# A change to a kernel

A Trainium2 kernel in Tile for eight cores. Each change is traced through the code before it is run; then its result is given, and at the end why.

## The inputs

From the reference program:

~~~python
D_MODEL = 1024
BATCH = 1
SEQ = 512
DEPTH = 2
HEAD_DIM = 64
Q_BLOCK = 128
SCALE = HEAD_DIM ** -0.5
A_HEADS = 4
B_HEADS = 6
C_HEADS = 6
D_PAIRS = ((128, 1), (512, 4), (2048, 16))
D_GROUPS = len(D_PAIRS)
D_HEADS_PER_GROUP = 2
D_HEADS = D_GROUPS * D_HEADS_PER_GROUP
N_BRANCH = 4
FFN_HIDDEN = 2816
REL_BUCKETS = 32
REL_MAX_DIST = 128
REL_HEADS = A_HEADS + D_HEADS
RMS_EPS = 1e-6
NEG_INF = -1e30
IN_SPLITS = (
    A_HEADS * 2 * HEAD_DIM, A_HEADS * 2 * HEAD_DIM, A_HEADS * 2 * HEAD_DIM,
    B_HEADS * HEAD_DIM, B_HEADS * HEAD_DIM, B_HEADS * HEAD_DIM,
    C_HEADS * HEAD_DIM, C_HEADS * HEAD_DIM, C_HEADS * HEAD_DIM, C_HEADS,
    D_HEADS * HEAD_DIM, D_HEADS * HEAD_DIM, D_HEADS * HEAD_DIM,
    N_BRANCH * D_MODEL,
)
D_IN = sum(IN_SPLITS)
BRANCH_WIDTHS = (A_HEADS * 2 * HEAD_DIM, B_HEADS * HEAD_DIM, C_HEADS * HEAD_DIM, D_HEADS_PER_GROUP * HEAD_DIM)
kernel_name = 'hybrid_gated_parallel_mixers'
_drawn_inputs = setup_float32
def setup_float32(seed: int = 0) -> dict:
    key = jax.random.key(0)
    ks = iter(jax.random.split(key, 32))
    L, D = DEPTH, D_MODEL
    def nrm(shape, scale):
        return jax.random.normal(next(ks), shape, jnp.float32) * scale
    def gain(shape):
        return 1.0 + nrm(shape, 0.02)
    return {
        'x': nrm((BATCH, SEQ, D), 1.0),
        'rel_table': nrm((REL_BUCKETS, REL_HEADS), 0.2),
        'ffn1_norm': gain((L, D)),
        'ffn1_w_in': nrm((L, D, 2 * FFN_HIDDEN), D ** -0.5),
        'ffn1_w_out': nrm((L, FFN_HIDDEN, D), FFN_HIDDEN ** -0.5),
        'mix_norm': gain((L, D)),
        'w_in': nrm((L, D, D_IN), D ** -0.5),
        'gate_bias': nrm((L, N_BRANCH * D), 0.02),
        'forget_bias': 2.0 + nrm((L, C_HEADS), 0.1),
        'a_q_norm': gain((L, HEAD_DIM)),
        'a_k_norm': gain((L, HEAD_DIM)),
        'a_lambda': nrm((L, 4, HEAD_DIM), 0.1),
        'a_subln': gain((L, 2 * HEAD_DIM)),
        'c_q_norm': gain((L, HEAD_DIM)),
        'c_k_norm': gain((L, HEAD_DIM)),
        'd_q_norm': gain((L, HEAD_DIM)),
        'd_k_norm': gain((L, HEAD_DIM)),
        'w_branch': jnp.concatenate([nrm((L, w, D), w ** -0.5) for w in BRANCH_WIDTHS], axis=1),
        'w_out': nrm((L, D, D), D ** -0.5),
        'ffn2_norm': gain((L, D)),
        'ffn2_w_in': nrm((L, D, 2 * FFN_HIDDEN), D ** -0.5),
        'ffn2_w_out': nrm((L, FFN_HIDDEN, D), FFN_HIDDEN ** -0.5),
    }
def setup_float32(seed=0):
    import zlib
    import numpy as np
    out = dict(_drawn_inputs(seed))
    spreads = {}
    factors = {'ffn1_norm': 4.053,
     'gate_bias': 8.0,
     'forget_bias': 32.288,
     'a_q_norm': 5.078,
     'a_k_norm': 4.835,
     'a_subln': 16.699,
     'c_q_norm': 8.0,
     'c_k_norm': 8.0,
     'd_q_norm': 8.0,
     'd_k_norm': 8.0,
     'ffn2_norm': 5.795}
    for name, (base, spread) in spreads.items():
        noise = np.random.default_rng([zlib.crc32(name.encode()), seed]).standard_normal(out[name].shape)
        drawn = base * np.exp(spread * noise) if base else spread * noise
        out[name] = __import__('jax').numpy.asarray(drawn.astype(out[name].dtype))
    for name, factor in factors.items():
        out[name] = (out[name] * factor).astype(out[name].dtype)
    return out
def setup_inputs():
    return {k: jnp.asarray(v).astype(jnp.bfloat16) for k, v in setup_float32(0).items()}
~~~

## The kernel

This version passes the check below. Parts that the changes do not touch are left out, as marked.

~~~python
import math
import numpy as np
import ml_dtypes
import concourse.bass as bass
from concourse import mybir
BF = mybir.dt.bfloat16
F16 = mybir.dt.float16
F32 = mybir.dt.float32
ACT = mybir.ActivationFunctionType
ALU = mybir.AluOpType
AX = mybir.AxisListType
GROUPS = [list(range(8))]
# ... lines 13 to 15 left out
CLAMP = -44.0
# ... lines 17 to 30 left out
def _consts():
# ... lines 32 to 36 left out
    ones = np.ones((128, 128), np.float32)
# ... lines 38 to 41 left out
    tri = -(i[:, None] >= i[None, :]).astype(np.float32)
    cb = np.concatenate([eye, anti, anti64, ones, blk, cmask, sneg], 1).astype(ml_dtypes.bfloat16)
    ch = np.concatenate([eye, smul, tri, -ones], 1).astype(np.float16)
    n1 = 511 - np.arange(768)
    n2 = 4 * (127 - np.arange(192))
    nn = np.concatenate([n1, n2])
    oh = (np.arange(32)[:, None] == _bucket(np.maximum(nn, 0))[None, :]).astype(ml_dtypes.bfloat16)
    mk = np.zeros((10, 960), np.float32)
# ... lines 50 to 54 left out
def kernel(tc, ins, outs):
    nc = tc.nc
    L = 2
# ... lines 58 to 62 left out
    oh_d = nc.inline_tensor(oh_np, name="koh")
    mk_d = nc.inline_tensor(mk_np, name="kmk")
    pid = nc.sync.partition_id()
    pa, pe_ = pid // 2, pid % 2
    ph, pr = pid // 4, pid % 4
    pb = (pid * 3) // 4
# ... lines 69 to 71 left out
    with ExitStack() as st:
        wp = st.enter_context(tc.sbuf_pool(name="wts", bufs=1))
        wf = st.enter_context(tc.sbuf_pool(name="wf", bufs=2))
        cp = st.enter_context(tc.sbuf_pool(name="cst", bufs=1))
        kv = st.enter_context(tc.sbuf_pool(name="kv", bufs=1))
        big = st.enter_context(tc.sbuf_pool(name="big", bufs=1))
        wk = st.enter_context(tc.sbuf_pool(name="wk", bufs=1))
        mm = st.enter_context(tc.psum_pool(name="mm", bufs=4))
        dp = st.enter_context(tc.tile_pool(name="dp", bufs=1, space=bass.MemoryType.DRAM))
        nc.scalar.preload_act_table_set("natural_log_exp_and_others")
        def PS(c):
            return mm.tile([128, 512], F32, name=f"ps{c}")
# ... lines 84 to 86 left out
        cb = cp.tile([128, cb_np.shape[1]], BF, name="cb")
        nc.sync.dma_start(out=cb[:], in_=cb_d[:, :])
        ident, anti, anti64 = cb[:, 0:128], cb[:, 128:256], cb[:, 256:320]
        ones, blk = cb[:, 320:448], cb[:, 448:576]
        cmask, sneg = cb[:, 576:704], cb[:, 704:832]
        ch = cp.tile([128, ch_np.shape[1]], F16, name="ch")
        nc.sync.dma_start(out=ch[:], in_=ch_d[:, :])
        identh, smul, tri, mones = ch[:, 0:128], ch[:, 128:256], ch[:, 256:384], ch[:, 384:512]
# ... lines 95 to 116 stand in the diff
        def load_mix(l):
            wi = ins["w_in"][l].rearrange("(k p) f -> p k f", p=128)
            t = wp.tile([128, 8, 1408], BF, name=f"wm{l}", tag="wm")
            def ld(dst, n, off):
                wload(out=t[:, :, dst:dst + n], in_=wi[:, :, bass.ds(off, n)])
            ld(0, 128, pa * 128)
            ld(128, 128, pa * 128 + 512)
            ld(256, 64, pb * 64 + 2688)
            ld(320, 64, pb * 64 + 1536)
            ld(384, 64, pb * 64 + 3072)
            ld(448, 64, pb * 64 + 1920)
            ld(512, 64, ph * 64 + 4230)
            ld(576, 1, pb + 3840)
            for g in range(3):
                ld(640 + 64 * g, 64, ph * 64 + 3846 + 128 * g)
                if g:
                    ld(768 + 64 * g, 64, ph * 64 + 4230 + 128 * g)
            ld(960, 128, pa * 128 + 1024)
            ld(1088, 64, pb * 64 + 2304)
            ld(1152, 64, pb * 64 + 3456)
            for g in range(3):
                ld(1216 + 64 * g, 64, ph * 64 + 4614 + 128 * g)
            gt = wp.tile([128, 8, 512], BF, name=f"wg{l}", tag="wg")
            for b in range(4):
                wload(out=gt[:, :, 128 * b:128 * b + 128],
                                  in_=wi[:, :, bass.ds(pid * 128 + 4998 + 1024 * b, 128)])
            wb = ins["w_branch"][l]
            wA = wp.tile([128, 4, 128], BF, name=f"wA{l}", tag="wA")
            wload(out=wA[:], in_=wb[0:512, bass.ds(pid * 128, 128)].rearrange("(a p) f -> p a f", p=128))
            wBC = wp.tile([128, 6, 128], BF, name=f"wBC{l}", tag="wBC")
            wload(out=wBC[0:64], in_=wb[512:896, bass.ds(pid * 128, 128)].rearrange("(a p) f -> p a f", p=64))
            wload(out=wBC[64:128], in_=wb[896:1280, bass.ds(pid * 128, 128)].rearrange("(a p) f -> p a f", p=64))
            wD = wp.tile([64, 2, 128], BF, name=f"wD{l}", tag="wD")
            wload(out=wD[:], in_=wb[1280:1408, bass.ds(pid * 128, 128)].rearrange("(a p) f -> p a f", p=64))
# ... lines 151 to 180 stand in the diff
        for c in range(2):
            nc.gpsimd.memset(pays[c][64:128, 384:448], 0.0)
        eps = cp.tile([128, 1], F32, name="eps")
# ... lines 184 to 189 stand in the diff
            nc.tensor.matmul(xps[:, 64 * k:64 * k + 64], lhsT=xin[:, 128 * k:128 * k + 128], rhs=ident[0:64, 0:64],
                             start=True, stop=True)
        for c in range(2):
            nc.vector.tensor_copy(xo[c][:], xps[:].rearrange("p (k c t) -> p k c t", k=8, c=2)[:, :, c, :])
        colps = PS(1)
        nc.tensor.matmul(colps[:, 0:48], lhsT=stf[:, :], rhs=ident[0:48, 0:48], start=True, stop=True)
        colf = cp.tile([128, 48], F32, name="colf")
        nc.vector.tensor_copy(colf[:], colps[:, 0:48])
        lam_init = [0.8 - 0.6 * math.exp(-0.3 * l) for l in range(L)]
        def setup_late():
            colp2 = PS(0)
            nc.tensor.matmul(colp2[:, 0:32], lhsT=stg[:, :], rhs=ident[0:32, 0:32], start=True, stop=True)
            col = cp.tile([128, 32], F32, name="col")
            nc.vector.tensor_copy(col[:], colp2[:, 0:32])
            for cq in (10, 14, 18):
                nc.vector.tensor_scalar(col[:, cq:cq + 2], col[:, cq:cq + 2], 0.125, None, op0=ALU.mult)
            for l in range(L):
                nc.vector.tensor_scalar(col[:, 8 + l:9 + l], col[:, 8 + l:9 + l], 1.0 - lam_init[l], None, op0=ALU.mult)
            fb = cp.tile([128, 2], F32, name="fb")
            nc.vector.tensor_copy(fb[64:65, :], fbt[64:65, :])
            lp = cp.tile([128, L, 2, 64], F32, name="lp")
            for l in range(L):
                lv = lamt[:, l, :, :].rearrange("p (a b) d -> p a b d", b=2)
                nc.vector.tensor_tensor(lp[:, l], lv[:, :, 0, :], lv[:, :, 1, :], op=ALU.mult)
            ls = cp.tile([128, 2 * L], F32, name="ls")
            nc.vector.tensor_reduce(ls[:], lp[:].rearrange("p l a d -> p (l a) d"), axis=AX.X, op=ALU.add)
            nc.scalar.activation(ls[:], ls[:], ACT.Exp)
            nlam = cp.tile([128, L], F32, name="nlam")
            for l in range(L):
                nc.vector.tensor_tensor(nlam[:, l:l + 1], ls[:, 2 * l + 1:2 * l + 2], ls[:, 2 * l:2 * l + 1], op=ALU.subtract)
                nc.vector.tensor_scalar(nlam[:, l:l + 1], nlam[:, l:l + 1], -lam_init[l], None, op0=ALU.add)
            bv = wk.tile([10, 960], BF, name="bv", tag="G0")
            for o, n in ((0, 512), (512, 448)):
                bps = PS(0)
                nc.tensor.matmul(bps[0:10, 0:n], lhsT=tbl[:, :], rhs=oh[:, o:o + n], start=True, stop=True)
                nc.vector.tensor_tensor(bv[:, o:o + n], bps[0:10, 0:n], mk[:, o:o + n], op=ALU.add)
            bd = dp.tile([10, 960], BF, name="bd")
            nc.sync.dma_start(out=bd[:], in_=bv[:])
            BA = cp.tile([128, 512], BF, name="BA")
            BD0 = cp.tile([64, 384], BF, name="BD0")
            BD12 = cp.tile([64, 2, 128], BF, name="BD12")
            def toep(dst, off, ap):
                src = bd[:]
                nc.sync.dma_start(out=dst, in_=bass.AP(src.tensor, src.offset + off, ap))
            toep(BA[:], pa * 960 + (1 - pe_), [[2, 128], [1, 512]])
            toep(BD0[:], (ph + 4) * 960 + (131 - pr), [[4, 64], [1, 384]])
            toep(BD12[:, 0, :], (ph + 6) * 960 + 768, [[1, 64], [1, 128]])
            toep(BD12[:, 1, :], (ph + 8) * 960 + 768, [[1, 64], [1, 128]])
            return nlam, BA, BD0, BD12, col, fb
        def allgather(out, in_, c):
            with tc.collective(replica_groups=GROUPS, shared_outs=[out], sems=1, stream=f"s{c}") as cc:
# ... lines 241 to 243 left out
        def alltoall(out, in_, c):
            with tc.collective(replica_groups=GROUPS, shared_outs=[out], sems=1, stream=f"s{c}") as cc:
# ... lines 246 to 248 left out
        def rstd(dst, ps, n, np_=128, base=0):
            nc.scalar.activation(dst, ps, ACT.Ln, bias=eps[base:base + np_, :], scale=1.0 / n)
            nc.scalar.activation(dst, dst, ACT.Exp, scale=-0.5)
        def TF(c):
            return wk.tile([128, 512], F32, name=f"tf{c}", bufs=4)
        def TH(c, dt=F16):
            return wk.tile([128, 512], dt, name=f"th{c}" if dt == F16 else f"tb{c}", tag=f"th{c}", bufs=6)
        def SM(c, shape, dt, name):
            return wk.tile(shape, dt, name=f"{name}{c}", bufs=1)
        def norm_gather(c, g0):
            with tc.high_priority(HP):
                sq = TH(c, BF)
                nc.scalar.activation(sq[:, 0:256], xo[c][:].rearrange("p k t -> p (k t)"), ACT.Square)
                ps = PS(c)
                for k in range(8):
                    nc.tensor.matmul(ps[:, 0:T8], lhsT=ones, rhs=sq[:, T8 * k:T8 * k + T8], start=(k == 0), stop=(k == 7))
                xg = SM(c, [128, 8, T8], F32, "xg")
                nc.vector.tensor_tensor(xg[:], xo[c][:], colf[:, g0:g0 + 8].unsqueeze(2).broadcast_to([128, 8, T8]), op=ALU.mult)
                r = SM(c, [128, T8], F32, "rx")
                rstd(r[:], ps[:, 0:T8], 1024.0)
                h = SM(c, [128, 8, T8], F16, "hx")
# ... lines 270 to 289 stand in the diff
                ps = PS(c)
                for d in range(2):
                    dt = 2 * dt2 + d
                    for j, (w_, r_) in enumerate(zip(wos, rhss)):
                        nc.tensor.matmul(ps[:, 256 * d:256 * d + 256], lhsT=w_[:, 128 * dt:128 * dt + 128], rhs=r_,
                                         start=(j == 0), stop=(j == len(wos) - 1))
                dst = part[:, :, 64 * dt2:64 * dt2 + 64].rearrange("p s (d t) -> p d s t", d=2)
# ... lines 297 to 302 left out
        def ffn(c, l, w, g0):
            wi, wo = W[w, l]
            hT = yield from norm_gather(c, g0)
            act = [SM(c, [128, 256], F16, f"act{j}") for j in range(3)]
            for j in range(3):
                n = 128 if j < 2 else 96
                ps = PS(c)
                for o in range(2):
                    for k in range(8):
                        nc.tensor.matmul(ps[0:n, 256 * o:256 * o + 256], lhsT=wi[:, k, 352 * o + 128 * j:352 * o + 128 * j + n],
                                         rhs=hk(hT, k), start=(k == 0), stop=(k == 7))
                t = TF(c)
                gc, e = t[0:n, 0:256], t[0:n, 256:512]
                nc.vector.tensor_scalar(gc, ps[0:n, 0:256], CLAMP, None, op0=ALU.max)
                nc.scalar.activation(e, gc, ACT.Exp, scale=-1.0)
                nc.scalar.activation(e, e, ACT.Ln, bias=1.0)
# ... lines 319 to 327 stand in the diff
            nlam, BA, BD0, BD12, col, fb = LATE[0]
            if c == 0:
                KV[l] = dict(
                    kA=kv.tile([128, 512], F16, name="kA"), kC=kv.tile([64, 512], F16, name="kC"),
                    kB=kv.tile([128, 512], F16, name="kB"), kD0=kv.tile([64, 512], F16, name="kD0"),
                    kD12=kv.tile([64, 2, 128], F16, name="kD12"), V=kv.tile([128, 4, 320], F16, name="V"),
                    V12=kv.tile([128, 128], F16, name="V12"), cumf=kv.tile([128, 512], F32, name="cumf"))
            d_ = KV[l]
            kA, kC, kB, kD0, kD12, V, V12, cumf = (d_[n] for n in ("kA", "kC", "kB", "kD0", "kD12", "V", "V12", "cumf"))
            t0 = 256 * c
            Lk = t0 + 256
            nkb = 2 * c + 2
            pay = pays[c]
            gaq, gak, gcq, gck, gdq, gdk = (col[:, 10 + 2 * i + l:11 + 2 * i + l] for i in range(6))
            hT = yield from norm_gather(c, 16 + 8 * l)
            hv = hT[:].rearrange("p r (k t) -> p k r t", k=8)
            hD = big.tile([128, 8, 64], F16, name=f"hD{c}")
            nc.vector.tensor_copy(hD[:].rearrange("p k (r t) -> p k r t", r=8), hv[:, :, :, bass.ds(vr, 8, 4)])
            hA = big.tile([128, 8, 128], F16, name=f"hA{c}")
            nc.vector.tensor_copy(hA[:].rearrange("p k (r t) -> p k r t", r=8), hv[:, :, :, bass.ds(ve, 16, 2)])
            hN = big.tile([128, 8, 256], F16, name=f"hN{c}", tag=f"hp{c}")
            nc.vector.tensor_copy(hN[:].rearrange("p k (r t) -> p k r t", r=8), hv)
            def proj(out, src, col0, n):
                for k in range(8):
                    nc.tensor.matmul(out, lhsT=wm[:, k, col0:col0 + n], rhs=hk(src, k) if src is hT else src[:, k, :],
                                     start=(k == 0), stop=(k == 7))
            def qknorm(pss, spans, items):
                sq, rs = TH(c, BF), TF(c)
                ss = PS(c)
                for (p0, p1, a, b) in spans:
                    nc.scalar.activation(sq[p0:p1, a:b], pss[p0:p1, a:b], ACT.Square)
                    nc.tensor.matmul(ss[p0:p1, a:b], lhsT=blk[p0:p1, p0:p1], rhs=sq[p0:p1, a:b], start=True, stop=True)
# ... lines 360 to 378 stand in the diff
            nc.vector.tensor_scalar(X, psD[64:65, 0:256], fb[64:65, l:l + 1], None, op0=ALU.add)
            nc.scalar.activation(Y, X, ACT.Abs)
            nc.scalar.activation(Y, Y, ACT.Exp, scale=-1.0)
            nc.scalar.activation(Y, Y, ACT.Ln, bias=1.0)
            nc.vector.scalar_tensor_tensor(Y, X, 0.0, Y, op0=ALU.min, op1=ALU.subtract)
            cur = cumf[64:65, t0:t0 + 256]
            nc.vector.tensor_tensor_scan(cur, onesrow[64:65, :], Y, 0.0 if c == 0 else cumf[64:65, t0 - 1:t0],
                                         op0=ALU.mult, op1=ALU.subtract)
            nr = ncum[:, t0:t0 + 256]
            nc.vector.tensor_copy(nr[64:65, :], cur)
            nc.vector.tensor_tensor(X, cur, nr[64:65, :], op=ALU.subtract)
            nc.vector.tensor_copy(nr[0:1, :], X)
# ... lines 391 to 396 stand in the diff
            for bi, lst in enumerate(zc):
                z = PS(c)
                for ii, (o, q0, n) in enumerate(lst):
                    kb = 2 * bi + ii
                    loc[kb] = (bi, o, q0, n)
                    nc.tensor.matmul(z[:, o:o + n], lhsT=kB[64:128, 128 * kb:128 * kb + 128], rhs=qB[64:128, q0:q0 + n],
                                     start=(ii == 0), stop=(kb < 2 * c), skip_group_check=True)
                    if kb >= 2 * c:
                        nc.tensor.matmul(z[:, o:o + 128], lhsT=ident, rhs=sneg, start=False, stop=True, skip_group_check=True)
                w_ = lst[-1][0] + lst[-1][2]
                ab = TF(c)
                u = TH(c)
                nc.scalar.activation(ab[:, 0:w_], z[:, 0:w_], ACT.Abs)
                nc.scalar.activation(ab[:, 0:w_], ab[:, 0:w_], ACT.Exp, scale=-1.0)
                nc.scalar.activation(ab[:, 0:w_], ab[:, 0:w_], ACT.Ln, bias=1.0)
# ... lines 412 to 446 stand in the diff
                s = PS(c)
                nc.tensor.matmul(s[:, 0:Lb], lhsT=qC[:, 128 * b:128 * b + 128], rhs=kC[:, 0:Lb], start=True, stop=False, skip_group_check=True)
                nc.tensor.matmul(s[:, 0:Lb], lhsT=ones[0:65, :], rhs=ncum[0:65, 0:Lb], start=False, stop=False, skip_group_check=True)
                nc.tensor.matmul(s[:, Lb - 128:Lb], lhsT=ident, rhs=cmask, start=False, stop=True, skip_group_check=True)
                nm = SM(c, [128, 4], F32, f"nmC{b}")
                nc.vector.tensor_reduce(nm[:, 0:1], s[:, 0:Lb], axis=AX.X, op=ALU.max, negate=True)
                p = TH(c)
                nc.scalar.activation(p[:, 0:Lb], s[:, 0:Lb], ACT.Exp, bias=nm[:, 0:1], accum_out=nm[:, 1:2])
                nc.vector.reciprocal(nm[:, 2:3], nm[:, 1:2])
                dg = SM(c, [128, 128], F16, f"dgC{b}")
# ... lines 457 to 462 stand in the diff
                s = PS(c)
                nc.tensor.matmul(s[:, 0:Lk], lhsT=qA[64 * m:64 * m + 64, :], rhs=kA[64 * m:64 * m + 64, 0:Lk], start=True, stop=False,
                                 skip_group_check=True)
                nc.tensor.matmul(s[:, 0:Lk], lhsT=anti, rhs=BA[:, 512 - Lk:512], start=False, stop=True, skip_group_check=True)
                nc.vector.tensor_reduce(nmA[:, m:m + 1], s[:, 0:Lk], axis=AX.X, op=ALU.max, negate=True)
                p = TH(c)
                nc.scalar.activation(p[:, 0:Lk], s[:, 0:Lk], ACT.Exp, bias=nmA[:, m:m + 1], accum_out=nmA[:, 2 + m:3 + m])
                pm.append(p)
            nc.vector.reciprocal(nmA[:, 4:6], nmA[:, 2:4])
# ... lines 472 to 521 stand in the diff
            s0, s1 = PS(c), PS(c)
            nc.tensor.matmul(s0[0:64, 0:W0], lhsT=qD0[:], rhs=kD0[:, j0:Lk], start=True, stop=False, skip_group_check=True)
            nc.tensor.matmul(s0[0:64, 0:W0], lhsT=anti64[0:64, :], rhs=BD0[:, 384 - W0:384], start=False, stop=True, skip_group_check=True)
            for g in range(2):
                o = s1[0:64, W1 * g:W1 * g + W1]
                nc.tensor.matmul(o, lhsT=qD12[:, g, :], rhs=kD12[:, g, 0:W1], start=True, stop=False, skip_group_check=True)
# ... lines 528 to 530 left out
            nc.vector.tensor_reduce(nd[:, 1:2], s1[0:64, 0:2 * W1], axis=AX.X, op=ALU.max, negate=True)
            nc.vector.tensor_tensor(nd[:, 2:3], nd[:, 0:1], nd[:, 1:2], op=ALU.min)
            pd = SM(c, [64, 640], F16, "pd")
            nc.scalar.activation(pd[:, 0:W0], s0[0:64, 0:W0], ACT.Exp, bias=nd[:, 2:3], accum_out=nd[:, 3:4])
            nc.scalar.activation(pd[:, 384:384 + 2 * W1], s1[0:64, 0:2 * W1], ACT.Exp, bias=nd[:, 2:3], accum_out=nd[:, 4:5])
            nc.vector.tensor_tensor(nd[:, 5:6], nd[:, 3:4], nd[:, 4:5], op=ALU.add)
# ... lines 537 to 542 stand in the diff
                nc.tensor.matmul(tp[:, 64 * i:64 * i + 64], lhsT=pd[:, 128 * i:128 * i + 128], rhs=dgD[:], start=True, stop=True)
# ... lines 544 to 576 stand in the diff
            for i, pc in enumerate(HEADCORE):
                nc.tensor.matmul(pcd[:, 0:256], lhsT=wBC[0:64, i, :], rhs=oall[0:64, pc, 128:384], start=(i == 0), stop=(i == 5))
            for i, pc in enumerate(HEADCORE):
                nc.tensor.matmul(pab[:, 256:512], lhsT=wBC[64:128, i, :], rhs=oall[64:128, pc, 128:384], start=(i == 0), stop=(i == 5))
# ... lines 581 to 583 left out
            def gated(b, src, e):
# ... lines 585 to 589 left out
                    src = src.rearrange("p (e i) -> p i e", e=e)
                nc.vector.tensor_tensor(m, src, g, op=ALU.mult)
            gated(0, pab[:, 0:256], 2)
            gated(1, pcd[:, 0:256], 1)
# ... lines 594 to 605 stand in the diff
                yield from mix(c, l)
                yield from ffn(c, l, "ffn2", 32 + 8 * l)
            xb = SM(c, [128, 8, T8], BF, "xb")
            nc.vector.tensor_copy(xb[:], xo[c][:])
            ob = wk.tile([32, 1024], BF, name="obo", tag=f"G{c}")
            for hf in range(2):
                ps = PS(c)
                for k in range(4):
                    nc.tensor.matmul(ps[0:32, 128 * k:128 * k + 128], lhsT=xb[:, 4 * hf + k, :], rhs=ident, start=True, stop=True)
                if hf:
# ... lines 616 to 636 stand in the diff
~~~

## The check

Each version is built for the chip and then run in the instruction-level simulator with its race detector on. The run must end, and the outputs must be finite and agree with the reference within bounds. A version can fail by a data race, a semaphore race, a deadlock, NaN or inf, wrong values, a read of memory that it has not written, or a refusal by the build. The simulator fills memory that was never written with NaN and refuses most reads of bytes that still belong to an earlier tile. Tile gives a tile its slot at its first write; tiles of one tag take their slots in the order in which the code first writes them, while other ready work may be reordered; a deadlock over slots is found when the kernel is built. The race detector takes semaphore waits and drains, with what follows from them, as order. Queue order serves between TensorE's matmuls and transposes, except in the row-tile case below; on another engine it does not order a compute instruction's write after an earlier compute instruction's read, whatever the distance. It also counts as data races, when nothing orders them, two engines on one PSUM bank and 32-partition quadrant, reads included; two matmuls from different row tiles of one tiling mode into one bank and quadrant; and two Pool instructions in which different Q7 cores both read or both write the same 16 partitions, the cores being counted from each operand's start partition. A wait on an engine's compute instruction covers its earlier compute instructions. Most reads of SBUF or PSUM bytes last written under another tensor's name are refused, padding included.

## Change 1, to the kernel above

~~~diff
--- before.py
+++ after.py
@@ -95,22 +95,44 @@
         stf = cp.tile([48, 128], BF, name="stf")
         for i, n in enumerate(("ffn1_norm", "mix_norm", "ffn2_norm")):
             nc.sync.dma_start(out=stf[16 * i:16 * i + 16, :], in_=ins[n].rearrange("l (k p) -> (l k) p", p=128))
+        stg = cp.tile([32, 128], BF, name="stg")
+        nc.gpsimd.memset(stg[:], 0.0)
+        tbl = cp.tile([32, 10], BF, name="tbl")
+        oh = big.tile([32, 960], BF, name="oh", tag="oall1")
+        mk = big.tile([10, 960], F32, name="mk", tag="oall0")
+        lamt = cp.tile([128, L, 4, 64], BF, name="lamt")
+        fbt = cp.tile([128, 2], BF, name="fbt")
+        def small_loads():
+            nc.sync.dma_start(out=stg[0:8, :],
+                              in_=ins["gate_bias"].rearrange("l (b f) -> (l b) f", b=4)[:, bass.ds(pid * 128, 128)])
+            nc.sync.dma_start(out=stg[8:10, :], in_=ins["a_subln"][:, :])
+            for i, n in enumerate(("a_q_norm", "a_k_norm", "c_q_norm", "c_k_norm", "d_q_norm", "d_k_norm")):
+                nc.sync.dma_start(out=stg[10 + 2 * i:12 + 2 * i, :].rearrange("l (h d) -> l h d", h=2),
+                                  in_=ins[n][:, :].unsqueeze(1).broadcast_to([2, 2, 64]))
+            nc.sync.dma_start(out=tbl[:], in_=ins["rel_table"][:, :])
+            nc.sync.dma_start(out=oh[:], in_=oh_d[:, :])
+            nc.sync.dma_start(out=mk[:], in_=mk_d[:, :])
+            nc.sync.dma_start(out=lamt[:].rearrange("p l a d -> p (l a d)"),
+                              in_=ins["a_lambda"].rearrange("l a d -> (l a d)").partition_broadcast(128))
+            nc.sync.dma_start(out=fbt[64:65, 0:2], in_=ins["forget_bias"][:, bass.ds(pb, 1)].rearrange("l o -> o l"))
         W = {}
         paced = []
         def wload(out, in_):
             d = nc.sync.dma_start(out=out, in_=in_)
-            if len(paced) >= 3:
-                tc.add_manual_dep(d.ins, paced[-3].ins.name,
+            if len(paced) >= 2:
+                tc.add_manual_dep(d.ins, paced[-2].ins.name,
                                   mybir.DependencyInfo(mybir.DependencyClass.Sync, mybir.DependencyReason.DATA), reason="pace")
             paced.append(d)
-        def load_ffn(l, w):
+        def load_ffn(l, w, first=False):
             wi = ins[w + "_w_in"][l].rearrange("(k p) f -> p k f", p=128)
             t = wf.tile([128, 8, 704], BF, name="fi")
             for half in range(2):
                 wload(out=t[:, :, 352 * half:352 * half + 352],
-                                  in_=wi[:, :, bass.ds(pid * 352 + 2816 * half, 352)])
+                      in_=wi[:, :, bass.ds(pid * 352 + 2816 * half, 352)])
             o = wf.tile([128, 3, 1024], BF, name="fo")
             wo = ins[w + "_w_out"][l]
+            if first:
+                small_loads()
             wload(out=o[:, 0:2, :], in_=wo[0:256, :].rearrange("(j p) d -> p j d", p=128))
             wload(out=o[0:96, 2, :], in_=wo[256:352, :])
             W[w, l] = (t, o)
@@ -151,30 +173,6 @@
             wo = wp.tile([128, 1024], BF, name=f"wo{l}", tag="wo")
             wload(out=wo[:], in_=ins["w_out"][l])
             W["mix", l] = (t, gt, wA, wBC, wD, wo)
-        load_ffn(0, "ffn1")
-        stg = cp.tile([32, 128], BF, name="stg")
-        nc.gpsimd.memset(stg[:], 0.0)
-        for l in range(L):
-            nc.sync.dma_start(
-                out=stg[4 * l:4 + 4 * l, :],
-                in_=ins["gate_bias"][l].rearrange("(b f) -> b f", b=4)[:, bass.ds(pid * 128, 128)],
-            )
-        nc.sync.dma_start(out=stg[8:10, :], in_=ins["a_subln"][:, :])
-        for i, n in enumerate(("a_q_norm", "a_k_norm", "c_q_norm", "c_k_norm", "d_q_norm", "d_k_norm")):
-            for hf in range(2):
-                nc.sync.dma_start(out=stg[10 + 2 * i:12 + 2 * i, 64 * hf:64 * hf + 64], in_=ins[n][:, :])
-        fbt = cp.tile([128, 2], BF, name="fbt")
-        for l in range(L):
-            nc.sync.dma_start(out=fbt[64:65, l:l + 1], in_=ins["forget_bias"][l:l + 1, bass.ds(pb, 1)])
-        lamt = cp.tile([128, L, 4, 64], BF, name="lamt")
-        for l in range(L):
-            nc.sync.dma_start(out=lamt[:, l, :, :], in_=ins["a_lambda"][l].partition_broadcast(128))
-        oh = big.tile([32, 960], BF, name="oh", tag="oall1")
-        nc.sync.dma_start(out=oh[:], in_=oh_d[:, :])
-        mk = big.tile([10, 960], F32, name="mk", tag="oall0")
-        nc.sync.dma_start(out=mk[:], in_=mk_d[:, :])
-        tbl = cp.tile([32, 10], BF, name="tbl")
-        nc.sync.dma_start(out=tbl[:], in_=ins["rel_table"][:, :])
         ncum = cp.tile([128, 512], BF, name="ncum")
         nc.gpsimd.memset(ncum[:], 0.0)
         pays = [cp.tile([128, 448], F16, name=f"pay{c}") for c in range(2)]
@@ -184,6 +182,7 @@
         nc.vector.memset(eps[:], EPS)
         onesrow = cp.tile([128, 256], F32, name="onesrow")
         nc.vector.memset(onesrow[:], 1.0)
+        load_ffn(0, "ffn1", True)
         xo = [cp.tile([128, 8, T8], F32, name=f"xo{c}") for c in range(2)]
         xps = PS(0)
         for k in range(8):
@@ -270,20 +269,21 @@
                 nc.vector.tensor_tensor(h[:], xg[:], r[:].unsqueeze(1).broadcast_to([128, 8, T8]), op=ALU.mult)
                 hT = big.tile([128, 8, 256], F16, name=f"hT{c}")
                 allgather(hT[:], h[:].rearrange("p k t -> p (k t)"), c)
-            yield
+            yield 0.2, 4.2
             return hT
         def hk(hT, k):
             return hT[:, :, T8 * k:T8 * k + T8]
-        def residual(c, part, scale):
+        def residual(c, part, scale, odur):
             r8 = big.tile([128, 8, 256], F16, name=f"r8{c}")
             alltoall(r8[:], part[:], c)
-            yield
+            yield odur, 3.4
             with tc.high_priority(HP):
                 ps = PS(c)
                 for r in range(8):
                     nc.tensor.matmul(ps[:, 0:256], lhsT=identh, rhs=r8[:, r, :], start=(r == 0), stop=(r == 7))
                 nc.vector.scalar_tensor_tensor(xo[c][:], ps[:, 0:256].rearrange("p (k t) -> p k t", k=8), scale, xo[c][:],
                                                op0=ALU.mult, op1=ALU.add)
+            yield 1.05, 1.0
         def project_out(c, wos, rhss):
             part = big.tile([128, 8, 256], F16, name=f"part{c}", tag=f"hp{c}")
             for dt2 in range(4):
@@ -319,9 +319,10 @@
                 nc.scalar.activation(e, e, ACT.Exp, scale=-1.0)
                 nc.vector.tensor_tensor(gc, gc, ps[0:n, 256:512], op=ALU.mult)
                 nc.vector.tensor_tensor(act[j][0:n, :], gc, e, op=ALU.mult)
+                yield 2.1, 0.0 if j < 2 else 1.0
             ns = (128, 128, 96)
             part = project_out(c, [wo[0:ns[j], j, :] for j in range(3)], [act[j][0:ns[j], :] for j in range(3)])
-            yield from residual(c, part, 0.5)
+            yield from residual(c, part, 0.5, 3.1)
         KV = {}
         def mix(c, l):
             wm, wg, wA, wBC, wD, wo = W["mix", l]
@@ -360,19 +361,33 @@
                     rstd(rs[p0:p1, a:b], ss[p0:p1, a:b], 64.0, p1 - p0, p0)
                 for (dst, p0, p1, a, b, g) in items:
                     nc.vector.scalar_tensor_tensor(dst, pss[p0:p1, a:b], g[p0:p1, :], rs[p0:p1, a:b], op0=ALU.mult, op1=ALU.mult)
+            def value_block(jj):
+                ps = PS(c)
+                for k in range(8):
+                    nc.tensor.matmul(ps[:, 0:320], lhsT=hN[:, k, 128 * jj:128 * jj + 128], rhs=wm[:, k, 960:1280],
+                                     start=(k == 0), stop=(k == 7))
+                if jj:
+                    nc.scalar.copy(V[:, 2 * c + jj, :], ps[:, 0:320])
+                else:
+                    nc.vector.tensor_copy(V[:, 2 * c + jj, :], ps[:, 0:320])
             psC = PS(c)
             proj(psC[:, 0:256], hT, 256, 128)
             proj(psC[:, 256:512], hT, 384, 128)
             qB = SM(c, [128, 256], F16, "qB")
             nc.scalar.activation(qB[64:128, :], psC[64:128, 0:256], ACT.Copy, scale=0.125)
             nc.scalar.activation(kB[64:128, t0:t0 + 256], psC[64:128, 256:512], ACT.Copy)
+            yield 2.1, 0.0
             psD = PS(c)
             proj(psD[0:65, 0:256], hT, 512, 65)
+            qC = SM(c, [64, 256], F16, "qC")
+            psA = PS(c)
+            proj(psA[:, 128:384], hT, 128, 128)
+            yield 2.1, 0.0
+            qknorm(psC, [(0, 64, 0, 512)], [(qC[:], 0, 64, 0, 256, gcq), (kC[:, t0:t0 + 256], 0, 64, 256, 512, gck)])
             proj(psD[0:64, 256:320], hD, 640, 64)
             proj(psD[:, 320:384], hD, 704, 128)
             proj(psD[:, 384:448], hD, 832, 128)
-            qC = SM(c, [64, 256], F16, "qC")
-            qknorm(psC, [(0, 64, 0, 512)], [(qC[:], 0, 64, 0, 256, gcq), (kC[:, t0:t0 + 256], 0, 64, 256, 512, gck)])
+            proj(psA[:, 0:128], hA, 0, 128)
             fx = SM(c, [128, 256], F32, "fx")
             fe = SM(c, [128, 256], F32, "fe")
             X, Y = fx[64:65, :], fe[64:65, :]
@@ -391,6 +406,17 @@
             fy = SM(c, [128, 256], BF, "fy")
             nc.vector.tensor_copy(fy[64:65, :], X)
             nc.vector.tensor_tensor(nr[32:33, :], X, fy[64:65, :], op=ALU.subtract)
+            yield 1.8, 0.0
+            value_block(0)
+            yield 1.3, 0.0
+            qA = SM(c, [128, 128], F16, "qA")
+            qknorm(psA, [(0, 128, 0, 384)], [(qA[:], 0, 128, 0, 128, gaq), (kA[:, t0:t0 + 256], 0, 128, 128, 384, gak)])
+            qD0 = SM(c, [64, 64], F16, "qD0")
+            qD12 = SM(c, [64, 2, 64], F16, "qD12")
+            qknorm(psD, [(0, 64, 0, 320), (0, 128, 320, 448)],
+                   [(kD0[:, t0:t0 + 256], 0, 64, 0, 256, gdk), (qD0[:], 0, 64, 256, 320, gdq),
+                    *[(qD12[:, g, :], 64 * g, 64 * g + 64, 320, 384, gdq) for g in range(2)],
+                    *[(kD12[:, g, 64 * c:64 * c + 64], 64 * g, 64 * g + 64, 384, 448, gdk) for g in range(2)]])
             zc = [[(0, 0, 256), (256, 128, 128)]] if c == 0 else [[(0, 0, 256), (256, 0, 256)], [(0, 0, 256), (256, 128, 128)]]
             loc = {}
             Z, U = [], []
@@ -412,35 +438,28 @@
                 nc.vector.scalar_tensor_tensor(u[:, 0:w_], z[:, 0:w_], 0.0, ab[:, 0:w_], op0=ALU.max, op1=ALU.add)
                 Z.append(z)
                 U.append(u)
-            psA = PS(c)
-            proj(psA[:, 128:384], hT, 128, 128)
-            proj(psA[:, 0:128], hA, 0, 128)
-            qA = SM(c, [128, 128], F16, "qA")
-            qknorm(psA, [(0, 128, 0, 384)], [(qA[:], 0, 128, 0, 128, gaq), (kA[:, t0:t0 + 256], 0, 128, 128, 384, gak)])
-            for jj in range(2):
+            yield 0.8 + 0.5 * c, 0.0
+            value_block(1)
+            ps = PS(c)
+            for k in range(8):
+                nc.tensor.matmul(ps[64 * c:64 * c + 64, 0:128], lhsT=hD[:, k, :], rhs=wm[:, k, 1280:1408], start=(k == 0), stop=(k == 7))
+            nc.scalar.copy(V12[64 * c:64 * c + 64, :], ps[64 * c:64 * c + 64, 0:128])
+            yield 1.8, 0.0
+            G = SM(c, [128, 1024], F32, "G")
+            def gate_pair(b2):
                 ps = PS(c)
-                for k in range(8):
-                    nc.tensor.matmul(ps[:, 0:320], lhsT=hN[:, k, 128 * jj:128 * jj + 128], rhs=wm[:, k, 960:1280],
-                                     start=(k == 0), stop=(k == 7))
-                if jj:
-                    nc.scalar.copy(V[:, 2 * c + jj, :], ps[:, 0:320])
-                else:
-                    nc.vector.tensor_copy(V[:, 2 * c + jj, :], ps[:, 0:320])
-            for kb in range(nkb):
-                bi, o, q0, n = loc[kb]
-                z = Z[bi]
-                nc.tensor.matmul(z[:, o:o + n], lhsT=tri, rhs=U[bi][:, o:o + n], start=False, stop=(kb == nkb - 1), skip_group_check=True)
-                for k2 in range(kb + 1, nkb):
-                    b2, o2, q2, n2 = loc[k2]
-                    oo = o + (q2 - q0)
-                    nc.tensor.matmul(z[:, oo:oo + n2], lhsT=mones, rhs=U[b2][:, o2:o2 + n2], start=False, stop=(k2 == nkb - 1),
-                                     skip_group_check=True)
-            AT = []
-            for bi, lst in enumerate(zc):
-                w_ = lst[-1][0] + lst[-1][2]
-                a = TH(c)
-                nc.scalar.activation(a[:, 0:w_], Z[bi][:, 0:w_], ACT.Exp)
-                AT.append(a)
+                gx_ = TF(c)
+                for d in range(2):
+                    b = 2 * b2 + d
+                    for k in range(8):
+                        nc.tensor.matmul(ps[:, 256 * d:256 * d + 256], lhsT=wg[:, k, 128 * b:128 * b + 128], rhs=hk(hT, k),
+                                         start=(k == 0), stop=(k == 7))
+                    cb_ = 4 * l + b
+                    nc.vector.tensor_scalar(gx_[:, 256 * d:256 * d + 256], ps[:, 256 * d:256 * d + 256], col[:, cb_:cb_ + 1], CLAMP,
+                                            op0=ALU.add, op1=ALU.max)
+                nc.scalar.activation(gx_[:], gx_[:], ACT.Exp, scale=-1.0)
+                nc.scalar.activation(gx_[:], gx_[:], ACT.Ln, bias=1.0)
+                nc.scalar.activation(G[:, 512 * b2:512 * b2 + 512], gx_[:], ACT.Exp, scale=-1.0)
             PC, DG = [], []
             for b in range(2):
                 Lb = t0 + 128 * b + 128
@@ -457,6 +476,7 @@
                 nc.vector.tensor_scalar(dg[:], identh, nm[:, 2:3], None, op0=ALU.mult)
                 PC.append(p)
                 DG.append(dg)
+            yield 0.6 + 0.6 * c, 0.0
             nmA = SM(c, [128, 8], F32, "nmA")
             pm = []
             for m in range(2):
@@ -472,50 +492,23 @@
             dgA = [SM(c, [128, 128], F16, f"dgA{m}") for m in range(2)]
             nc.vector.tensor_scalar(dgA[0][:], identh, nmA[:, 4:5], None, op0=ALU.mult)
             nc.vector.tensor_scalar(dgA[1][:], identh, nmA[:, 5:6], nlam[:, l:l + 1], op0=ALU.mult, op1=ALU.mult)
-            ob = PS(c)
+            yield 0.5 + 0.5 * c, 0.0
             for kb in range(nkb):
                 bi, o, q0, n = loc[kb]
-                nc.tensor.matmul(ob[0:64, q0:q0 + n], lhsT=V[:, kb, 128:192], rhs=AT[bi][:, o:o + n], start=(kb == 0),
-                                 stop=(kb == nkb - 1), skip_group_check=True)
-            nc.vector.tensor_copy(pay[0:64, 128:384], ob[0:64, 0:256])
-            for b in range(2):
-                Lb = t0 + 128 * b + 128
-                tp = PS(c)
-                for kb in range(Lb // 128):
-                    nc.tensor.matmul(tp[:, 128 * kb:128 * kb + 128], lhsT=PC[b][:, 128 * kb:128 * kb + 128], rhs=DG[b][:], start=True, stop=True)
-                pt = TH(c)
-                nc.vector.tensor_copy(pt[:, 0:Lb], tp[:, 0:Lb])
-                oc = PS(c)
-                for kb in range(Lb // 128):
-                    nc.tensor.matmul(oc[64:128, 0:128], lhsT=V[:, kb, 192:256], rhs=pt[:, 128 * kb:128 * kb + 128],
-                                     start=(kb == 0), stop=(kb == Lb // 128 - 1))
-                nc.scalar.copy(pay[64:128, 128 + 128 * b:256 + 128 * b], oc[64:128, 0:128])
-            tp = PS(c)
-            for kb in range(nkb):
-                for m in range(2):
-                    nc.tensor.matmul(tp[:, 128 * kb:128 * kb + 128], lhsT=pm[m][:, 128 * kb:128 * kb + 128], rhs=dgA[m][:],
-                                     start=(m == 0), stop=(m == 1))
-            pt = TH(c)
-            nc.scalar.copy(pt[:, 0:Lk], tp[:, 0:Lk])
-            oa = PS(c)
-            for kb in range(nkb):
-                nc.tensor.matmul(oa[:, 0:128], lhsT=V[:, kb, 0:128], rhs=pt[:, 128 * kb:128 * kb + 128], start=(kb == 0), stop=(kb == nkb - 1))
-            sqo = SM(c, [128, 128], BF, "sqo")
-            nc.scalar.activation(sqo[:], oa[:, 0:128], ACT.Square)
-            nc.tensor.matmul(oa[:, 128:256], lhsT=ones, rhs=sqo[:], start=True, stop=True)
-            ro = SM(c, [128, 128], F32, "ro")
-            rstd(ro[:], oa[:, 128:256], 128.0)
-            nc.vector.scalar_tensor_tensor(pay[:, 0:128], oa[:, 0:128], col[:, 8 + l:9 + l], ro[:], op0=ALU.mult, op1=ALU.mult)
-            qD0 = SM(c, [64, 64], F16, "qD0")
-            qD12 = SM(c, [64, 2, 64], F16, "qD12")
-            qknorm(psD, [(0, 64, 0, 320), (0, 128, 320, 448)],
-                   [(kD0[:, t0:t0 + 256], 0, 64, 0, 256, gdk), (qD0[:], 0, 64, 256, 320, gdq),
-                    *[(qD12[:, g, :], 64 * g, 64 * g + 64, 320, 384, gdq) for g in range(2)],
-                    *[(kD12[:, g, 64 * c:64 * c + 64], 64 * g, 64 * g + 64, 384, 448, gdk) for g in range(2)]])
-            ps = PS(c)
-            for k in range(8):
-                nc.tensor.matmul(ps[64 * c:64 * c + 64, 0:128], lhsT=hD[:, k, :], rhs=wm[:, k, 1280:1408], start=(k == 0), stop=(k == 7))
-            nc.scalar.copy(V12[64 * c:64 * c + 64, :], ps[64 * c:64 * c + 64, 0:128])
+                z = Z[bi]
+                nc.tensor.matmul(z[:, o:o + n], lhsT=tri, rhs=U[bi][:, o:o + n], start=False, stop=(kb == nkb - 1), skip_group_check=True)
+                for k2 in range(kb + 1, nkb):
+                    b2, o2, q2, n2 = loc[k2]
+                    oo = o + (q2 - q0)
+                    nc.tensor.matmul(z[:, oo:oo + n2], lhsT=mones, rhs=U[b2][:, o2:o2 + n2], start=False, stop=(k2 == nkb - 1),
+                                     skip_group_check=True)
+            AT = []
+            for bi, lst in enumerate(zc):
+                w_ = lst[-1][0] + lst[-1][2]
+                a = TH(c)
+                nc.scalar.activation(a[:, 0:w_], Z[bi][:, 0:w_], ACT.Exp)
+                AT.append(a)
+            yield 0.5 + c, 0.0
             W0 = 256 if c == 0 else 384
             j0 = Lk - W0
             W1 = 64 * (c + 1)
@@ -537,6 +530,31 @@
             nc.vector.reciprocal(nd[:, 6:7], nd[:, 5:6])
             dgD = SM(c, [64, 64], F16, "dgD")
             nc.vector.tensor_scalar(dgD[:], identh[0:64, 0:64], nd[:, 6:7], None, op0=ALU.mult)
+            yield 0.6, 0.0
+            gate_pair(0)
+            yield 2.1, 0.0
+            ob = PS(c)
+            for kb in range(nkb):
+                bi, o, q0, n = loc[kb]
+                nc.tensor.matmul(ob[0:64, q0:q0 + n], lhsT=V[:, kb, 128:192], rhs=AT[bi][:, o:o + n], start=(kb == 0),
+                                 stop=(kb == nkb - 1), skip_group_check=True)
+            nc.vector.tensor_copy(pay[0:64, 128:384], ob[0:64, 0:256])
+            PTC = []
+            for b in range(2):
+                Lb = t0 + 128 * b + 128
+                tp = PS(c)
+                for kb in range(Lb // 128):
+                    nc.tensor.matmul(tp[:, 128 * kb:128 * kb + 128], lhsT=PC[b][:, 128 * kb:128 * kb + 128], rhs=DG[b][:], start=True, stop=True)
+                pt = TH(c)
+                nc.vector.tensor_copy(pt[:, 0:Lb], tp[:, 0:Lb])
+                PTC.append(pt)
+            tp = PS(c)
+            for kb in range(nkb):
+                for m in range(2):
+                    nc.tensor.matmul(tp[:, 128 * kb:128 * kb + 128], lhsT=pm[m][:, 128 * kb:128 * kb + 128], rhs=dgA[m][:],
+                                     start=(m == 0), stop=(m == 1))
+            ptA = TH(c)
+            nc.scalar.copy(ptA[:, 0:Lk], tp[:, 0:Lk])
             tp = PS(c)
             nb = W0 // 128
             for i in range(nb):
@@ -544,33 +562,37 @@
             for g in range(2):
                 nc.tensor.matmul(tp[0:W1, 192 + 64 * g:256 + 64 * g], lhsT=pd[:, 384 + W1 * g:384 + W1 * g + W1], rhs=dgD[:],
                                  start=True, stop=True)
-            pt = TH(c)
-            nc.vector.tensor_copy(pt[:, 0:64 * nb], tp[:, 0:64 * nb])
-            nc.vector.tensor_copy(pt[0:W1, 192:320], tp[0:W1, 192:320])
+            ptD = TH(c)
+            nc.vector.tensor_copy(ptD[:, 0:64 * nb], tp[:, 0:64 * nb])
+            nc.vector.tensor_copy(ptD[0:W1, 192:320], tp[0:W1, 192:320])
+            yield 1.0 + c, 0.8
+            oa = PS(c)
+            for kb in range(nkb):
+                nc.tensor.matmul(oa[:, 0:128], lhsT=V[:, kb, 0:128], rhs=ptA[:, 128 * kb:128 * kb + 128], start=(kb == 0), stop=(kb == nkb - 1))
+            sqo = SM(c, [128, 128], BF, "sqo")
+            nc.scalar.activation(sqo[:], oa[:, 0:128], ACT.Square)
+            for b in range(2):
+                Lb = t0 + 128 * b + 128
+                oc = PS(c)
+                for kb in range(Lb // 128):
+                    nc.tensor.matmul(oc[64:128, 0:128], lhsT=V[:, kb, 192:256], rhs=PTC[b][:, 128 * kb:128 * kb + 128],
+                                     start=(kb == 0), stop=(kb == Lb // 128 - 1))
+                nc.scalar.copy(pay[64:128, 128 + 128 * b:256 + 128 * b], oc[64:128, 0:128])
             od = PS(c)
             for i in range(nb):
-                nc.tensor.matmul(od[0:64, 0:64], lhsT=V[:, j0 // 128 + i, 256:320], rhs=pt[:, 64 * i:64 * i + 64], start=(i == 0), stop=False)
+                nc.tensor.matmul(od[0:64, 0:64], lhsT=V[:, j0 // 128 + i, 256:320], rhs=ptD[:, 64 * i:64 * i + 64], start=(i == 0), stop=False)
             for g in range(2):
-                nc.tensor.matmul(od[0:64, 0:64], lhsT=V12[0:W1, 64 * g:64 * g + 64], rhs=pt[0:W1, 192 + 64 * g:256 + 64 * g], start=False, stop=(g == 1))
+                nc.tensor.matmul(od[0:64, 0:64], lhsT=V12[0:W1, 64 * g:64 * g + 64], rhs=ptD[0:W1, 192 + 64 * g:256 + 64 * g], start=False, stop=(g == 1))
             nc.vector.tensor_copy(pay[0:64, 384:448], od[0:64, 0:64])
+            nc.tensor.matmul(oa[:, 128:256], lhsT=ones, rhs=sqo[:], start=True, stop=True)
+            ro = SM(c, [128, 128], F32, "ro")
+            rstd(ro[:], oa[:, 128:256], 128.0)
+            nc.vector.scalar_tensor_tensor(pay[:, 0:128], oa[:, 0:128], col[:, 8 + l:9 + l], ro[:], op0=ALU.mult, op1=ALU.mult)
             oall = big.tile([128, 8, 448], F16, name=f"oall{c}")
             allgather(oall[:], pay[:], c)
-            G = SM(c, [128, 1024], F32, "G")
-            for b2 in range(2):
-                ps = PS(c)
-                gx_ = TF(c)
-                for d in range(2):
-                    b = 2 * b2 + d
-                    for k in range(8):
-                        nc.tensor.matmul(ps[:, 256 * d:256 * d + 256], lhsT=wg[:, k, 128 * b:128 * b + 128], rhs=hk(hT, k),
-                                         start=(k == 0), stop=(k == 7))
-                    cb_ = 4 * l + b
-                    nc.vector.tensor_scalar(gx_[:, 256 * d:256 * d + 256], ps[:, 256 * d:256 * d + 256], col[:, cb_:cb_ + 1], CLAMP,
-                                            op0=ALU.add, op1=ALU.max)
-                nc.scalar.activation(gx_[:], gx_[:], ACT.Exp, scale=-1.0)
-                nc.scalar.activation(gx_[:], gx_[:], ACT.Ln, bias=1.0)
-                nc.scalar.activation(G[:, 512 * b2:512 * b2 + 512], gx_[:], ACT.Exp, scale=-1.0)
-            yield
+            yield 1.0, 0.0
+            gate_pair(1)
+            yield 2.1, 3.6
             pab, pcd = PS(c), PS(c)
             for a in range(4):
                 nc.tensor.matmul(pab[:, 0:256], lhsT=wA[:, a, :], rhs=oall[:, 2 * a:2 * a + 2, 0:128], start=(a == 0), stop=(a == 3))
@@ -594,12 +616,11 @@
             gated(2, pab[:, 256:512], 1)
             gated(3, pcd[:, 256:512], 4)
             nc.vector.tensor_tensor(mt[:, 0:2], mt[:, 0:2], mt[:, 2:4], op=ALU.add)
+            yield 2.4, 2.6
             mg = SM(c, [128, 256], F16, "mg")
             nc.vector.tensor_tensor(mg[:], mt[:, 0], mt[:, 1], op=ALU.add)
             part = project_out(c, [wo], [mg[:]])
-            yield from residual(c, part, 1.0)
-        load_mix(0)
-        LATE = []
+            yield from residual(c, part, 1.0, 1.05)
         def stream(c):
             for l in range(L):
                 yield from ffn(c, l, "ffn1", 8 * l)
@@ -616,21 +637,33 @@
                     nc.scalar.copy(ob[:, 512:1024], ps[0:32, :])
                 else:
                     nc.vector.tensor_copy(ob[:, 0:512], ps[0:32, :])
-            oa = wp.tile([32, 8, 1024], BF, name=f"oout{c}", tag=("wm", "wg")[0])
+            oa = wp.tile([32, 8, 1024], BF, name=f"oout{c}", tag="wm")
             allgather(oa[:], ob[:], c)
             nc.sync.dma_start(out=outs[0][0, 256 * c:256 * c + 256, :].rearrange("(r t) d -> t r d", r=8), in_=oa[:])
-        live = [stream(0), stream(1)]
-        rounds = 0
-        while live:
-            rounds += 1
-            if rounds == 3:
-                LATE.append(setup_late())
-                load_ffn(0, "ffn2")
-                load_ffn(1, "ffn1")
-                load_mix(1)
-                load_ffn(1, "ffn2")
-            for g in list(live):
+        load_mix(0)
+        LATE = []
+        live = {0: stream(0), 1: stream(1)}
+        ready = {0: 0.0, 1: 0.0}
+        pe_t = 0.0
+        segs = 0
+        with tc.manual_schedule(engines={mybir.EngineType.PE}):
+            while live:
+                c = min(live, key=lambda i: (max(ready[i], pe_t), ready[i], i))
                 try:
-                    next(g)
+                    dur, lat = next(live[c])
                 except StopIteration:
-                    live.remove(g)
+                    del live[c]
+                    continue
+                pe_t = max(pe_t, ready[c]) + dur
+                ready[c] = pe_t + lat
+                segs += 1
+                if segs == 2:
+                    wps = PS(0)
+                    for _ in range(14):
+                        nc.tensor.matmul(wps[:, 0:256], lhsT=ident, rhs=cb[:, 0:256], start=True, stop=True)
+                if segs == 4:
+                    LATE.append(setup_late())
+                    load_ffn(0, "ffn2")
+                    load_ffn(1, "ffn1")
+                    load_mix(1)
+                    load_ffn(1, "ffn2")
~~~

### Trace

1. Hunks in order.
 - Setup: `stg`, `tbl`, `oh`, `mk`, `lamt`, `fbt` are allocated earlier and their loads collected in `small_loads()`; several DMAs are merged.
 - `wload` pacing changes from three back to two back; `load_ffn` gains `first`, and its first call moves below the memsets.
 - Every `yield` now carries `(dur, lat)`; `residual` gets `odur` and a second yield; `ffn` yields after each `j`.
 - `mix` is cut into segments and reordered: `psA` earlier, `value_block`, `qknorm` of A and D before z, `gate_pair`, all `tp` copies grouped as `PTC`, `ptA`, `ptD`.
 - The driver picks streams by modelled time inside `tc.manual_schedule` for PE; `wps` warm-up matmuls come at `segs == 2`, late setup and the remaining loads at `segs == 4`.

2. Are the merged loads the same bytes? `gate_bias` is [2, 4096]; `"l (b f) -> (l b) f"` gives row step 1024 and 8 rows, then 128 columns at `pid*128`, into `stg[0:8]`, which replaces rows 0:4 and 4:8. The gain source [2, 64] becomes [2, 2, 64] with a repeat on the middle dim, matching `stg[10:12]` seen as l, h, d. A source may repeat, by the Trainium skill's DMA page. Six names fill rows 10 to 21; rows 22 to 31 stay zero from the memset. `lamt` takes 512 contiguous values per partition. `fbt[64:65, 0:2]` takes a [1, 2] source with step 6; the same page says a strided last dim lowers to one descriptor per element, which is slow but, into this tile, legal. All destinations are SBUF with partitions in dim 0.

3. Is every moved name defined before use? `small_loads` uses `pid`, `pb`, `oh_d`, `mk_d`, all set earlier. It is called in `load_ffn(0, "ffn1", True)`, ahead of `setup_late()`, so `stg`, `tbl`, `oh`, `mk`, `lamt` and `fbt` have writers traced before their reads. `oh` and `mk` hold the `oall1` and `oall0` slots; their last reads are in `setup_late` at segment 4, and the first `oall` write belongs to mix. Nothing crosses.

4. Does the new driver trace stream 1 ahead of data that stream 0 must write? `KV[l]` is created only by `c == 0`, and `cumf`, `kA`, `kC`, `V`, `ncum` pass from stream 0 to stream 1. Running the picker: c0 norm gives pe 0.2, ready 4.4; c1 gives 0.4, ready 4.6. Segment 3 is c0 (pe 6.5). For segment 4 the keys are (6.5, 6.5) and (6.5, 4.6), so c1 runs, pe 8.6, and `LATE` is filled. Then the streams alternate: c0 10.7, c1 12.8, c0 14.9, c1 17.0, c0 projection 20.1 (ready 23.5), c1 23.2 (ready 26.6), c0 residual 24.55, c0 enters mix at 25.75 (ready 29.95). c1 enters mix only at 28.85 (ready 33.05). `KV[0]` therefore exists.

5. Mix, layer 0, middle trips: c0 runs its first two segments by 34.15; c1 its first, 36.25; c0 the `cumf` and `kC` segment, 38.05; c1 second, 40.15; c0 `value_block(0)`, 41.45; c1's `cumf` segment, 43.25, reading `cumf[64:65, t0 - 1:t0]` already written. c0 z, which also carries the A and D `qknorm`, ends 44.05; c0 `value_block(1)` 47.15, before c1's z at 48.45. c1's C scores follow c0's `ncum` and `kC`; c1's A scores follow c0's `kA`. c1 reads `V` and `V12` near 65 to 68, long after c0 wrote them.

6. Can c0 reach layer 1 mix while c1 still reads layer 0 `ncum` or the single-slot `kv` tiles? c1's last such read is in the `oa`, `od` segment ending 68.05. c0 goes on to 73.05, residual, ffn2, ffn1 and enters layer 1 mix near 135.35, with c1 entering near 138.75. c0's lead stays about three units, so the pattern of step 5 repeats and no WAR is traced backwards.

7. PE is now in trace order: can five tiles of `ps{c}` be live? `mm` has 4 bufs per tag, two tags, eight banks. Peak early: `psC`, `psD`, `psA`, plus `ss` is 4. The `psC` readers need only earlier PE work, so `value_block(0)` gets a slot. Then `psD`, `psA`, `ss` is 3. For c = 1 two z tiles stay live while `value_block(1)`, the V12 tile, two C scores and two A scores come; each of those is released by ACT or DVE reads that need only earlier matmuls. After `AT` both z tiles go. Late: `oa`, `oc`, `oc`, `od` is 4, and the second write to `oa` needs no new slot. `gate_pair(1)` follows `od`'s copy. No cycle is seen.

8. And `th{c}`, 6 bufs? For c = 1: U0, U1, two C `p`, two A `p` make 6 live. `a = TH(c)` is the seventh, but both U tiles have their last read in the `tri`/`mones` matmuls traced just before, and those need no `a`. Then 4 `p` plus 2 `AT`; the first `pt` comes after `ob`, which frees `AT`. Afterwards `PTC` two, `ptA`, `ptD` are four. `tf{c}` tiles in the printed lines are transient with 4 bufs.

9. Are accumulations safe where groups moved? `proj(psA[:, 0:128], hA...)` starts after the group at 128:384 ended; `first_mm` clears bits, not data, by the PSUM page, and nothing adds there again. The same holds for `psD` and for `oa[:, 128:256]`. z keeps its bank to itself between its score matmuls and the `tri` pass, so the bits set there still make those matmuls add. ACT reading `oa` against PE writing another column is one bank; Tile serializes same-bank pairs of two engines.

10. Do the warm-up matmuls harm? `wps` is written with start and stop 14 times at [128, 256] from loaded `cb`, full rows, unread. Its slot passes to another PE tile, whose `lhsT` also starts at partition 0.

11. Could the weight loads block? At segment 4 `load_ffn(1, "ffn1")` waits for the layer 0 ffn1 tile, and `load_mix(1)` for mix 0; each is needed only later, and pacing waits only on earlier loads. `oout0` takes `wm` after both streams' layer 1 mix, `oout1` after `oout0`'s store; no matmul reads either one.

12. Other lifetimes: `hT{c}` now lasts to `gate_pair(1)`, before the next gather. `hN`, sharing `hp{c}` with `part`, is last read in `value_block(1)`. `G{c}` is written by both gate pairs ahead of `gated`; `bv` has left G0 by then. The bodies of the collectives, part of `gated` and `HP` are left out, so nothing is drawn from them.

13. Weighing: no fault found. The riskiest new access is stream 1's read of `cumf[64:65, t0 - 1:t0]` and of the shared K/V tiles under a time-driven order; the picker line `c = min(live, key=...)`, with c0 about three units ahead, closes it. The residual risk is a slot cycle under the manual PE order or a builder refusal. The forecast is a pass.

Verdict before the run: it passes the check (chance of passing: 80 in 100).

### Result

The version passed the check.

## Why change 1 passed

A near version deadlocked:

~~~text
concourse.bass_interp.DeadlockException: Deadlock detected!
Tile wm1_389 (needed by I-390, InstDMACopy from kernel.py::121) is waiting for a slot of tag 'wm' of pool 'wts' (bufs=1); all of that tag's slots are held by wm0_186.
Tile ps1_968 (needed by I-970, InstMatmult from kernel.py::360) is waiting for a slot of tag 'ps1' (without tag= or offset=, a tile's tag is its name) of pool 'mm' (bufs=4); all of that tag's slots are held by ps1_801, ps1_811, ps1_945, ps1_954.
If the tiles on a line above must be live at the same time, raise bufs= for their tag or give some of them another tag.
[cut]
~~~

From that version to this one (the hunks that bear on the fault; one other is left out):

~~~diff
--- before.py
+++ after.py
@@ -399,4 +408,14 @@
             nc.vector.tensor_tensor(nr[32:33, :], X, fy[64:65, :], op=ALU.subtract)
             yield 1.8, 0.0
+            value_block(0)
+            yield 1.3, 0.0
+            qA = SM(c, [128, 128], F16, "qA")
+            qknorm(psA, [(0, 128, 0, 384)], [(qA[:], 0, 128, 0, 128, gaq), (kA[:, t0:t0 + 256], 0, 128, 128, 384, gak)])
+            qD0 = SM(c, [64, 64], F16, "qD0")
+            qD12 = SM(c, [64, 2, 64], F16, "qD12")
+            qknorm(psD, [(0, 64, 0, 320), (0, 128, 320, 448)],
+                   [(kD0[:, t0:t0 + 256], 0, 64, 0, 256, gdk), (qD0[:], 0, 64, 256, 320, gdq),
+                    *[(qD12[:, g, :], 64 * g, 64 * g + 64, 320, 384, gdq) for g in range(2)],
+                    *[(kD12[:, g, 64 * c:64 * c + 64], 64 * g, 64 * g + 64, 384, 448, gdk) for g in range(2)]])
             zc = [[(0, 0, 256), (256, 128, 128)]] if c == 0 else [[(0, 0, 256), (256, 0, 256)], [(0, 0, 256), (256, 128, 128)]]
             loc = {}
@@ -420,27 +439,11 @@
                 Z.append(z)
                 U.append(u)
-            qA = SM(c, [128, 128], F16, "qA")
-            qknorm(psA, [(0, 128, 0, 384)], [(qA[:], 0, 128, 0, 128, gaq), (kA[:, t0:t0 + 256], 0, 128, 128, 384, gak)])
-            qD0 = SM(c, [64, 64], F16, "qD0")
-            qD12 = SM(c, [64, 2, 64], F16, "qD12")
-            qknorm(psD, [(0, 64, 0, 320), (0, 128, 320, 448)],
-                   [(kD0[:, t0:t0 + 256], 0, 64, 0, 256, gdk), (qD0[:], 0, 64, 256, 320, gdq),
-                    *[(qD12[:, g, :], 64 * g, 64 * g + 64, 320, 384, gdq) for g in range(2)],
-                    *[(kD12[:, g, 64 * c:64 * c + 64], 64 * g, 64 * g + 64, 384, 448, gdk) for g in range(2)]])
             yield 0.8 + 0.5 * c, 0.0
-            for jj in range(2):
-                ps = PS(c)
-                for k in range(8):
-                    nc.tensor.matmul(ps[:, 0:320], lhsT=hN[:, k, 128 * jj:128 * jj + 128], rhs=wm[:, k, 960:1280],
-                                     start=(k == 0), stop=(k == 7))
-                if jj:
-                    nc.scalar.copy(V[:, 2 * c + jj, :], ps[:, 0:320])
-                else:
-                    nc.vector.tensor_copy(V[:, 2 * c + jj, :], ps[:, 0:320])
+            value_block(1)
             ps = PS(c)
             for k in range(8):
                 nc.tensor.matmul(ps[64 * c:64 * c + 64, 0:128], lhsT=hD[:, k, :], rhs=wm[:, k, 1280:1408], start=(k == 0), stop=(k == 7))
             nc.scalar.copy(V12[64 * c:64 * c + 64, :], ps[64 * c:64 * c + 64, 0:128])
-            yield 3.1, 0.0
+            yield 1.8, 0.0
             G = SM(c, [128, 1024], F32, "G")
             def gate_pair(b2):
~~~

The rule comes from the code, `bufs=4` on `mm`, and from the message: a fifth live `ps1` tile must wait for a release.

In the near version the tightest place is stream 1 around z. `zc` has two entries for c = 1, and both z tiles stay held until the `tri`/`mones` matmuls, which stand later in the manual PE order, and the Exp into `AT` that reads their result.

In the near version `qknorm(psA, ...)` stood after that loop. `psA` and `psD`, still unread by their norms, plus two z tiles made four; `ss = PS(c)` was the fifth. The message lists four holders, `ps1_801`, `ps1_811`, `ps1_945`, `ps1_954` (`psD`, `psA`, z, z: from 945 to 954 is one pass of the z loop, with two matmuls, two tiles and four other instructions after the z tile). The waiter I-970 at `kernel.py::360` is the `ss` matmul, one line above the first context line of change 1's hunk at `+361`. Each holder's release needed that matmul or later ones on the same ordered queue. With one z, stream 0 needs exactly four. The `wm1` wait is a follower, since `wm0` serves the unfinished mix.

Here both `qknorm` calls precede `zc`. Apart from `psD` and `psA`, each `ss` meets only tiles whose readers need only earlier matmuls: the `value_block(0)` tile and, for the second norm, the first norm's `ss`; `psA` and `psD` can be released before z fills the tag.

On a chip. No chip run of this version is shown, and a pass in the simulator leaves that open.

The trace in hindsight. Step 7 decided it: "`psD`, `psA`, `ss` is 3" before z, then two z tiles with only transient tiles beside them. The `value_block(0)` tile or the other norm's `ss` can briefly make that four, still within `bufs=4`. Step 6 has one false phrase, "lead stays about three units": mix entries give 3.1 (25.75 and 28.85) and 3.4 (135.35 and 138.75), but the layer 0 ffn2 out-projection ends at 100.65 and 106.85, a lead of 6.2. Its conclusion stands. Step 13 repeats the phrase for the `cumf` read, where the lead is 5.2 (38.05 and 43.25); the order it relies on holds. The other times in steps 4 to 6 recount exactly. Step 13 ranked `cumf` riskiest, although the PSUM slots were tighter; the slot cycle it left as residual risk is settled by the pass. Step 12 set aside the collective bodies as left out.

To carry over. When PE is put in manual order, count the live PSUM tiles of each tag at every new first write, separately for the stream with more z tiles, and check that, wherever the tag is full, some holder's last reader needs neither the matmul that waits for the slot nor a later one.
